# A change to a kernel

A Trainium2 kernel in raw Bass. Each change is traced through the code before it is run; then its result is given, and at the end why.

## The inputs

From the reference program:

~~~python
D_MODEL = 1024
BATCH = 1
SEQ = 256
DEPTH = 2
LRU_WIDTH = D_MODEL // 2
LRU_HEADS = 8
LRU_HEAD_DIM = LRU_WIDTH // LRU_HEADS
CONV_WIDTH = 4
LRU_C = 8.0
RWKV_WIDTH = D_MODEL // 2
RWKV_HEAD_DIM = 64
RWKV_HEADS = RWKV_WIDTH // RWKV_HEAD_DIM
DECAY_LORA = 64
AAA_LORA = 64
GATE_LORA = 128
RWKV_IN = 3 * RWKV_WIDTH + DECAY_LORA + AAA_LORA + GATE_LORA
EVEN_IN = 2 * LRU_WIDTH + RWKV_IN
GN_EPS = 64e-5
DIFF_HEAD_DIM = 64
DIFF_HEADS = D_MODEL // (2 * DIFF_HEAD_DIM)
DIFF_V_DIM = 2 * DIFF_HEAD_DIM
QKV_DIM = 2 * DIFF_HEADS * 2 * DIFF_HEAD_DIM + DIFF_HEADS * DIFF_V_DIM
ROPE_DIM = DIFF_HEAD_DIM // 4
ROPE_THETA = 500000.0
Q_BLOCK = 128
FFN_DIM = 2816
N_EXPERTS = 8
TOP_K = 2
EXPERT_DIM = 3584
RMS_EPS = 1e-6
F32 = jnp.float32
GRID_W = 64
CTX_LEN = 256
QBLK = 128
ROPE_THETA_2 = 10000.0
EPS = 1e-6
POOL_GROUPS = 4
POOL_CH = 64
POOL_DIM = POOL_GROUPS * POOL_CH
POOL_WINDOWS = (2, 4, 8, 16)
HEAD_DIM = 64
GQA_HEADS = 12
GQA_KV_HEADS = 4
MLA_HEADS = 8
MLA_V = 64
def setup_inputs(seed=0):
    out = dict(first_inputs(seed))
    for name, value in second_inputs(seed + 1).items():
        if name != "x":
            out[name + "_2"] = value
    return out
def setup_inputs(seed=0):
    import zlib
    import numpy as np
    out = dict(_drawn_inputs(seed))
    spreads = {}
    factors = {'e_gate_a_b': 8.0,
     'e_gate_x_b': 8.0,
     'e_k_k': 4.963,
     'e_k_a': 2.825,
     'e_gn_w': 3.714,
     'e_gn_b': 3.824,
     'o_k_norm': 3.162,
     'o_lambda_q1': 2.693,
     'o_subln': 3.998,
     'ctx_2': 3.295,
     'l0_ada_b_2': 4.057,
     'l0_norm_mix_2': 5.975,
     'l0_norm_ffn_2': 2.684,
     'l0_pool_scale_2': 5.824,
     'l0_q_gain_2': 8.0,
     'l0_k_gain_2': 8.0,
     'l1_ada_b_2': 4.533,
     'l1_norm_mix_2': 8.0,
     'l1_norm_ffn_2': 2.964,
     'l1_mla_q_a_gain_2': 8.0,
     'l1_mla_kv_a_gain_2': 8.0,
     'l1_mla_w_uq_2': 4.619,
     'l1_mla_q_gain_2': 8.0,
     'l1_mla_k_gain_2': 8.0,
     'l1_na_q_gain_2': 8.0,
     'l1_na_k_gain_2': 8.0,
     'l1_na_rpb_2': 40.765}
    for name, (base, spread) in spreads.items():
        noise = np.random.default_rng([zlib.crc32(name.encode()), seed]).standard_normal(out[name].shape)
        drawn = base * np.exp(spread * noise) if base else spread * noise
        out[name] = jnp.asarray(drawn.astype(out[name].dtype))
    for name, factor in factors.items():
        out[name] = (out[name] * factor).astype(out[name].dtype)
    return out
~~~

## The kernel

This version passes the check below. Parts that the changes do not touch are left out, as marked.

~~~python
import math
import numpy as np
import concourse.bass as bass
from concourse import mybir
from contextlib import ExitStack
P = 128
D = 1024
KD = D // P
T = 256
NT = T // P
F_FFN = 2816
N_EXP = 8
# ... lines 13 to 44 left out
N_STREAM = N_SLOTS_PADDED + N_EXP * NB_EXP
# ... lines 46 to 48 left out
CAP = P
MAX_VISITS = N_EXP + 3
VECS = [("e_ln_mix", 8), ("e_ln_ffn", 8), ("o_ln_mix", 8), ("o_ln_ffn", 8),
# ... lines 52 to 65 left out
CONSTS = [("ident", 128), ("headones", 128), ("ones", 128), ("mask4", 512), ("level", 6 * 128),
          ("scanmask", T), ("causal", 128), ("rope64", 2 * NT * 32), ("rope32", 2 * NT * 16),
          ("iota", 128), ("freq", 8)]
# ... lines 69 to 77 left out
def program(nc, x_in, ctx_in, pos_in, pack_in, const_in, band_in, bias_in, stream_in, out):
# ... lines 79 to 85 left out
    MUL, ADD, SUB, MAX, MIN = ALU.mult, ALU.add, ALU.subtract, ALU.max, ALU.min
    ctx = ExitStack()
    with ctx:
# ... lines 89 to 106 left out
        psum = ctx.enter_context(nc.psum_tensor("psum", [P, 8, 512], f32))
        sems = {}
        def sem(name):
            if name not in sems:
                sems[name] = ctx.enter_context(nc.semaphore(name))
            return sems[name]
# ... lines 113 to 124 left out
        def vec(name, i=0, n=1):
            o = PACK[name][0] + i
            return pack[:, o:o + n]
# ... lines 128 to 130 left out
        def cst(name):
            o, n = CONST[name]
            return const[:, o:o + n]
        ident = cst("ident")
        slot_of = [ring[:, r * SLOT:(r + 1) * SLOT] for r in range(RING)]
        x_tm = x[:, :].rearrange("p (j d) -> p j d", j=NT)
# ... lines 137 to 141 left out
        O_XN, O_HT, O_W = 0, 2048, 6144
        xn = ar(O_XN, 2048, "p (j d) -> p j d", j=NT)
        hT = ar(O_HT, 4096, "p (k t) -> p k t", k=KD)
# ... lines 145 to 165 left out
        roots, rooted = [0], [0]
        eps_col, eps_root = sm("eps_col", 1), sm("eps_root", 1)
        def inverse_root_dve(dve, ssq, width):
            n = ssq.shape[1]
            step(dve, dve.tensor_scalar(mean_sq[:, 0:n], ssq, 1.0 / width, 1e-6, MUL, ADD), "rms_in")
            rooted[0] += 1
            dve.wait_ge(sem("rms_out"), rooted[0])
# ... lines 173 to 175 left out
        def squares_act(act):
            act.activation(eps_root, eps_col, ACT.Sqrt)
            for j in range(NT):
# ... lines 179 to 181 left out
                act.activation(xn[:, j, :], x_tm[:, j, :], ACT.Square, accum_out=ss[:, j:j + 1]).then_inc(sem("x_squares"), 1)
        def tokens_root_act(act, n):
            act.wait_ge(sem("x_squares"), squares[0])
            act.activation(inv_rms[:, 0:n], ss[:, 0:n], ACT.Sqrt, scale=1.0 / D, bias=eps_col).then_inc(sem("rms_out"), 1)
        def tokens_root_dve(dve, n):
            rooted[0] += 1
            dve.wait_ge(sem("rms_out"), rooted[0])
            step(dve, dve.reciprocal(inv_rms[:, 0:n], inv_rms[:, 0:n]), "dve_step")
            return inv_rms[:, 0:n]
        def root_act(act, n):
# ... lines 192 to 198 stand in the diff
            n = NT if rstd_ctx is None else 2 * NT
            rstd = tokens_root_dve(dve, n) if rooted else inverse_root_dve(dve, ss[:, 0:n], D)
            if rstd_ctx is not None:
                step(dve, dve.tensor_copy(rstd_ctx, rstd[:, NT:2 * NT]), "dve_step")
            dve.tensor_scalar(xn[:, 0, :], src[:, 0, :], rstd[:, 0:1], None, MUL)
            step(dve, dve.tensor_scalar(xn[:, 1, :], src[:, 1, :], rstd[:, 1:2], None, MUL), "norm_xn")
            if meanwhile:
                meanwhile()
# ... lines 207 to 218 stand in the diff
        def rows_hi_act(act, k, gain, hi, name):
            for c in range(KD):
                if c % 2 == 0:
                    act.wait_ge(sem("norm_tr"), 4 * k + c // 2 + 1)
                ins = act.activation(hi[:, c, :], chunk_ps(c), ACT.Copy, scale=gain(c))
                if c % 4 == 3:
                    ins.then_inc(sem(name), 1)
        def rows_lo_dve(dve, src, gain, hi, lo, hi_name, hi0, lo_name, filler, rstd_ctx=None):
            rstd = tokens_root_dve(dve, NT if rstd_ctx is None else 2 * NT)
            dve.tensor_scalar(rows_tm[:, 0, :], src[:, 0, :], rstd[:, 0:1], None, MUL)
            step(dve, dve.tensor_scalar(rows_tm[:, 1, :], src[:, 1, :], rstd[:, 1:2], None, MUL), "norm_xn")
            if rstd_ctx is not None:
                step(dve, dve.tensor_copy(rstd_ctx, rstd[:, NT:2 * NT]), "dve_step")
            filler()
            for half in range(2):
                dve.wait_ge(sem(hi_name), hi0 + half + 1)
                for c in range(4 * half, 4 * half + 4):
                    ins = dve.scalar_tensor_tensor(lo[:, c, :], chunk_ps(c), gain(c), hi[:, c, :].bitcast(f32), MUL, SUB)
                if half or lo_name == "px_lo":
                    ins.then_inc(sem(lo_name), 1)
            dve.sem_inc(sem("norm_half"), 1)
            dve.sem_inc(sem("norm_hT"), 1)
        def ctx_squares_dve(dve):
            dve.wait_ge(sem("ctx_in"), 32)
            for j in range(NT):
                step(dve, dve.tensor_tensor_reduce(xn[:, j, :], xc_tm[:, j, :], xc_tm[:, j, :], 1.0, 0.0, MUL, ADD,
                                                   ss[:, NT + j:NT + j + 1]), "dve_step")
        def idle_pe(pe, n, bank=7):
            for _ in range(n):
                pe.matmul(psum[:, bank, :], ident, cst("mask4"), start=True, stop=True)
        def norm_pe(pe, k, xn=xn, bank=0):
            pe.wait_ge(sem("norm_xn"), k + 1)
            for c in range(KD):
                for j in range(NT):
                    ins = pe.transpose(psum[:, bank + c // 2, (c % 2) * T + j * P:(c % 2) * T + j * P + P],
                                       xn[:, j, c * P:(c + 1) * P], ident)
                if c % 2:
                    ins.then_inc(sem("norm_tr"), 1)
# ... lines 257 to 267 left out
        def place(ph, t0, b0, i, it):
            return (ph + i) % RING, it + (t0 + (ph + i) // RING), it * RING + (b0 + i)
# ... lines 270 to 286 left out
        def down_pe(pe, f, at, i, first, last, marks=False):
# ... lines 288 to 291 left out
            for j in range(tiles):
                for hf in range(2):
                    dst = psum[:, f["bank"] - 2 * tiles + 2 * j + hf, :]
                    hi, lo = [d[:, i % 4, hf * 512:(hf + 1) * 512] for d in (d_hi, d_lo)]
                    h_hi, h_lo = f["h_hi"][:, b, j * P:(j + 1) * P], f["h_lo"][:, b, j * P:(j + 1) * P]
                    pe.matmul(dst, h_hi, hi, start=first, stop=False)
# ... lines 298 to 302 left out
        def blocks_pe(pe, f, ph, t0, b0, nb, spread):
            def gu(i, it=0):
                gate_up_pe(pe, f, place(ph, t0, b0, i, it), i)
            def dn(i, it=0):
                down_pe(pe, f, place(ph, t0, b0, i, it), i, i == 0, i == nb - 1, i == nb - 1)
# ... lines 308 to 311 left out
            with pe.Fori(0, loops) as it:
# ... lines 313 to 337 left out
        def blocks_act(act, f, ph, t0, b0, nb):
            def at(i, it=0):
                return place(ph, t0, b0, i, it)
# ... lines 341 to 347 left out
            with act.Fori(0, loops) as it:
# ... lines 349 to 352 left out
        def split_dve(dve, f, at, i, first=0, end=3):
            r, turn, blk = at
            for part in range(first, end):
                o = part * D
                hi, lo = [w[:, i % 2, o:o + D] if part < 2 else d[:, i % 4, :] for w, d in ((w_hi, d_hi), (w_lo, d_lo))]
                dve.wait_ge(sem(f["name"] + "_w_hi"), blk * 3 + (part + 1))
                ins = dve.tensor_tensor(lo, slot_of[r][:, o:o + D], hi.bitcast(f32), SUB)
                if part == 1:
                    ins.then_inc(sem(f["name"] + "_w_lo"), 1)
                elif part == 2:
                    ins.then_inc(f["used"][r], 1)
# ... lines 364 to 373 left out
        def blocks_dve(dve, f, ph, t0, b0, nb, spread):
            def at(i, it=0):
                return place(ph, t0, b0, i, it)
            def stage(i, it=0):
                hidden_dve(dve, f, at(i, it), i)
                if i + 2 < nb:
                    split_dve(dve, f, at(i + 2, it), i + 2)
# ... lines 381 to 397 left out
        def ffn_act(act, k, q, name, gain=None):
# ... lines 399 to 402 left out
            else:
                act.wait_ge(sem("norm_tr"), 4 * k + 4)
# ... lines 405 to 411 left out
        def ffn_x_hi_act(act, f, cond, ready=None):
            for half in range(2):
                ks = slice(4 * half, 4 * half + 4)
                if ready:
                    act.wait_ge(sem(("norm_half", "norm_hT")[half]), ready)
                act.activation(f["x_hi"][:, ks, :], hT[:, ks, T * cond:T * cond + T], ACT.Copy).then_inc(sem("x_hi"), 1)
# ... lines 418 to 468 left out
                step(dve, dve.tensor_tensor(tmp[:, cols], src, scale_row[:, cols], MUL), "dve_step")
                src = tmp[:, cols]
            step(dve, dve.tensor_tensor(dst[:, j, cols], dst[:, j, cols], src, ADD), name)
        def add_tile_dve(dve, dst, j, src, scale_row=None, tmp=None):
            if scale_row is not None:
                step(dve, dve.tensor_tensor(tmp, src, scale_row, MUL), "dve_step")
                src = tmp
            step(dve, dve.tensor_tensor(dst[:, j, :], dst[:, j, :], src, ADD), "dve_step")
# ... lines 477 to 489 left out
        def ada_act(act):
            act.wait_ge(sem("head_in"), 32)
            act.activation(scT, vec("cond", 0, 16), ACT.Silu).then_inc(sem("ada_silu"), 1)
# ... lines 493 to 532 left out
                step(dve, dve.tensor_reduce(dst, parts_ps, AX.X, ADD), "dve_step")
            step(dve, dve.tensor_tensor(mod[l], mod[l], b, ADD), "dve_step")
# ... lines 535 to 539 left out
                    step(dve, dve.scalar_tensor_tensor(geff[:, o:o + 8], sc, 1.0, g, ADD, MUL), "dve_step")
# ... lines 541 to 614 left out
            def S(ins, name="dve_step"):
                step(dve, ins, name)
# ... lines 617 to 652 left out
            def S(ins, name="dve_step"):
                step(dve, ins, name)
# ... lines 655 to 689 left out
        def lru_act(act):
# ... lines 691 to 702 left out
            act.activation(u2, u1, ACT.Sigmoid, scale=2.0 * math.sqrt(2.0 / math.pi)).then_inc(sem("lru_act"), 1)
# ... lines 704 to 715 left out
            def S(ins, name="dve_step"):
                step(dve, ins, name)
# ... lines 718 to 759 left out
        def rwkv_in_act(act):
# ... lines 761 to 781 left out
            act.activation(t4, t4, ACT.Exp, scale=-1.0).then_inc(sem("rw_act"), 1)
# ... lines 783 to 984 left out
            def S(ins, name="dve_step"):
                step(dve, ins, name)
# ... lines 987 to 1014 left out
            def S(ins, name="dve_step"):
                step(dve, ins, name)
# ... lines 1017 to 1075 left out
            def S(ins, name="dve_step"):
                step(dve, ins, name)
# ... lines 1078 to 1161 left out
            step(dve, dve.tensor_tensor(sq, v, v, MUL), "dve_step")
            step(dve, dve.tensor_reduce(ssq, sq, AX.X, ADD), "dve_step")
            rstd = inverse_root_dve(dve, ssq, width)
            step(dve, dve.tensor_tensor(v, v, rstd.unsqueeze(2).to_broadcast([P, groups, width]), MUL), "dve_step")
            if gain is not None:
                step(dve, dve.tensor_tensor(v, v, gain.unsqueeze(1).to_broadcast([P, groups, width]), MUL), "dve_step")
        def rope_dve(dve, x1, x2, cos, sin, tmp, shape):
            a, b = tmp
            step(dve, dve.tensor_tensor(a, x1, sin, MUL), "dve_step")
            step(dve, dve.tensor_tensor(b, x2, sin, MUL), "dve_step")
            step(dve, dve.tensor_tensor(x1, x1, cos, MUL), "dve_step")
            step(dve, dve.tensor_tensor(x2, x2, cos, MUL), "dve_step")
            step(dve, dve.tensor_tensor(x1, x1, b, SUB), "dve_step")
            step(dve, dve.tensor_tensor(x2, x2, a, ADD), "dve_step")
# ... lines 1176 to 1199 left out
            def S(ins, name="dve_step"):
                step(dve, ins, name)
# ... lines 1202 to 1229 left out
        def diff_dve(dve):
            def S(ins, name="dve_step"):
                step(dve, ins, name)
# ... lines 1233 to 1235 left out
            for s in range(N_QKV):
                for i in next_pieces(qkv_split, s):
                    piece_dve(dve, qkv_split, i)
                if s in (2, 3, 5, 6):
# ... lines 1240 to 1247 left out
                    if j:
                        dve.sem_inc(sem("df_rope"), 1)
# ... lines 1250 to 1283 left out
        def diff_act(act):
# ... lines 1285 to 1292 left out
            def exps(n):
# ... lines 1294 to 1297 left out
                for i in range(2):
                    ins = act.activation(dP[:, u, i, 0:w], psum[:, b + i, 0:w], ACT.Exp, bias=d_mx[:, b + i:b + i + 1],
                                         scale=0.125, accum_out=d_rs[:, b + i:b + i + 1])
# ... lines 1301 to 1326 left out
            act.activation(hT[:, 0:4, 0:T], psum[:, 0:2, :].rearrange("p b (c t) -> p (b c) t", c=2), ACT.Copy, scale=subc)\
               .then_inc(sem("mix_fm_act"), 1)
        def diff_pe(pe):
# ... lines 1330 to 1342 left out
            def scores(n):
# ... lines 1344 to 1351 left out
                for i in range(2):
                    ins = pe.matmul(psum[:, b + i, w - P:w], ident, cst("causal"), start=False, stop=True)
# ... lines 1354 to 1388 left out
            out_proj_pe(pe, FIRST["o_out"], hT, range(NT))
        logit = sm("logit", 16)
        top = sm("top", 16)
        topf = sm("topf", 4)
# ... lines 1393 to 1395 left out
        topi = sb("topi", 16, u32)
# ... lines 1397 to 1399 left out
        pick = parts(7168, NT * CAP, "p (j s) -> p j s", j=NT)
# ... lines 1401 to 1405 left out
        gate_s, gate_t = sm("gate_s", 1), sm("gate_t", NT)
        before = ar(8960, P)
        NV = MAX_VISITS + 1
        sel, pos, wgt = [ar(9088 + 16 * i, 16, "p (e j) -> p e j", j=NT) for i in range(3)]
        vsel, vpos, vwgt = [ar(9152 + 2 * NV * i, 2 * NV) for i in range(3)]
        xe_hi, xe_lo = [parts(27648 + D * i, D, "p (k s) -> p k s", k=KD) for i in range(2)]
        AHEAD = 4
        GATHER_AT = 8
        experts = {"name": "moe", "ready": e_ready, "used": e_used, "ahead": AHEAD}
# ... lines 1415 to 1417 left out
        which = ar(10144, 24, "p (n e) -> p n e", e=N_EXP)
        which_tmp = ar(10168, 48, "p (n e) -> p n e", e=N_EXP)
# ... lines 1420 to 1424 left out
        def moe_more(eng):
            eng.wait_ge(sem("moe_plan"), 1)
            return eng.value_load(plan_i[0:1, 12:13], min_val=N_EXP - 1, max_val=MAX_VISITS - 1)
        def moe_count(eng):
            eng.wait_ge(sem("moe_plan"), 1)
            return eng.value_load(plan_i[0:1, 0:1], min_val=N_EXP, max_val=MAX_VISITS)
        def rows_hi(j, ks=slice(0, KD)):
            return row_parts[:, ks, T + j * P:T + (j + 1) * P]
        def moe_pick_rows_pe(pe, dst, k):
            for j in range(NT):
                pe.matmul(dst, rows_hi(j, k), pick[:, j, :], start=(j == 0), stop=False)
                ins = pe.matmul(dst, xn_lo[:, j, k * P:(k + 1) * P], pick[:, j, :], start=False, stop=(j == NT - 1))
            return ins
        def moe_gather_pe(pe, v):
            pe.wait_ge(sem("moe_pick"), v + 1)
            for half in range(2):
                for c in range(4):
                    k = 4 * half + c
                    ins = moe_pick_rows_pe(pe, psum[:, 6 + half, c * CAP:(c + 1) * CAP], k)
                ins.then_inc(sem("moe_gather"), 1)
        def moe_gate_up_pe(pe, at, i, wait_h=True, chunk=None, ctx_part=None):
# ... lines 1446 to 1456 left out
            if i in (2, 3):
                ins = pe.transpose(psum[:, 6 + b, 3 * P:4 * P], pick[:, i - 2, :].bitcast(f32), ident)
                if i == 2:
                    for j in range(NT):
                        ins = pe.matmul(psum[:, 6 + b, 2 * P:2 * P + 1], pick[:, j, :].bitcast(f32), gate_t[:, j:j + 1],
# ... lines 1462 to 1464 left out
            elif ctx_part is not None:
                c, j = ctx_part
                ins = pe.transpose(psum[:, 6 + b, 3 * P:4 * P], xn[:, j, c * P:(c + 1) * P], ident)
# ... lines 1468 to 1472 left out
        def moe_down_pe(pe, at, i):
# ... lines 1474 to 1479 left out
                hi, lo = [d[:, i % 4, hf * 512:(hf + 1) * 512] for d in (d_hi, d_lo)]
                pe.matmul(dst, eh_hi[:, b, :], hi, start=(i == 0), stop=False)
                pe.matmul(dst, eh_hi[:, b, :], lo, start=False, stop=False)
                ins = pe.matmul(dst, eh_lo[:, b, :], hi, start=False, stop=(i == NB_EXP - 1))
# ... lines 1484 to 1490 stand in the diff
                                    mat("router")[:, 8 * k:8 * k + 8], start=(k == 0), stop=(k == KD - 1))
            ins.then_inc(sem("moe_routed"), 1)
            def first_sum(j):
                for hf in range(2):
                    pe.matmul(psum[:, 2 * j + hf, :], ident, x_tm[:, j, hf * 512:(hf + 1) * 512],
                              start=True, stop=False)
            first_sum(0)
            pe.wait_ge(sem("moe_sel"), 1)
            pe.matmul(psum[:, 7, 0:8], before, sel[:, :, 0], start=True, stop=True)
            pe.matmul(psum[:, 7, 8:16], cst("ones"), sel[:, :, 0], start=True, stop=False)
            pe.matmul(psum[:, 7, 8:16], before, sel[:, :, 1], start=False, stop=True)
# ... lines 1502 to 1511 stand in the diff
            pe.wait_ge(sem("moe_gate"), 1)
            def visit(v, more):
                def at(i, it=0):
                    return place(0, v * G_EXP, v * NB_EXP, i, it)
                def step_pe(i, it=0, chunk=None, ctx_part=None):
                    if chunk == 0:
                        pe.wait_ge(sem("moe_pick"), v + 2)
                    if ctx_part == (0, 0):
                        pe.wait_ge(sem("ctx_xn"), 1)
                    moe_gate_up_pe(pe, at(i + 1, it), i + 1, True, chunk, ctx_part)
                    moe_transpose_pe(pe, at(i, it), i)
                    moe_down_pe(pe, at(i - 1, it), i - 1)
                flat = 15 if more else 19
                for i in range(1, flat):
                    step_pe(i, 0, chunk_at(i + 1) if more else None, None if more else ctx_part_at(i + 1))
                with pe.Fori(0, (NB_EXP - 1 - flat) // RING) as it:
                    for u in range(RING):
                        step_pe(flat + u, it)
                last = NB_EXP - 1
                moe_transpose_pe(pe, at(last), last)
                moe_down_pe(pe, at(last - 1), last - 1)
                moe_down_pe(pe, at(last), last)
                if more:
                    pe.wait_ge(sem("moe_xe"), v + 2)
                    moe_gate_up_pe(pe, at(NB_EXP), NB_EXP)
                pe.wait_ge(sem("moe_out_act"), 2 * v + 2)
                for j in range(NT):
                    for hf in range(2):
                        pe.matmul(psum[:, 2 * j + hf, :], giveT[:, j, :], oute_hi[:, hf, :], start=False, stop=False)
                pe.wait_ge(sem("moe_out_dve"), v + 1)
                for j in range(NT):
                    for hf in range(2):
                        ins = pe.matmul(psum[:, 2 * j + hf, :], giveT[:, j, :], oute_lo[hf], start=False,
                                        stop=not more)
                    if not more:
                        ins.then_inc(sem("moe_sum"), 1)
                if more:
                    moe_transpose_pe(pe, at(NB_EXP), NB_EXP)
                    moe_gate_up_pe(pe, at(NB_EXP + 1), NB_EXP + 1)
            moe_transpose_pe(pe, place(0, 0, 0, 0, 0), 0)
            with pe.Fori(0, n_more) as v:
                visit(v, True)
            visit(n_more, False)
        def moe_xe_act(act, v):
            act.wait_ge(sem("moe_gather"), 2 * v + 2)
            for dst in (xe, xe_hi):
                for c in range(4, 8):
                    ins = act.activation(dst[:, c, :], psum[:, 7, (c - 4) * CAP:(c - 3) * CAP], ACT.Copy,
                                         scale=vec("o_ln_ffn", c))
            ins.then_inc(sem("moe_xe_hi"), 1)
        def moe_silu_act(act, at, i):
            r, turn, blk = at
            act.wait_ge(sem("moe_gu"), blk + 1)
            act.activation(e_silu[:, i % 2, :], psum[:, 6 + i % 2, 0:FBLK], ACT.Silu).then_inc(sem("moe_silu"), 1)
        def moe_hi_act(act, at, i):
            r, turn, blk = at
# ... lines 1568 to 1574 stand in the diff
            split_act(act, experts, place(0, 0, 0, 0, 0), 0)
            act.wait_ge(sem("moe_top"), 1)
            act.activation(gts[:, 0:2], gts[:, 2:4], ACT.Exp).then_inc(sem("moe_exp"), 1)
            act.activation(junk[:, 0:2], cst("freq")[:, 0:2], ACT.Silu)
            n_more = moe_more(act)
            moe_xe_act(act, 0)
            split_act(act, experts, place(0, 0, 0, 1, 0), 1)
            def visit(v, more):
                def at(i, it=0):
                    return place(0, v * G_EXP, v * NB_EXP, i, it)
                def stage(i, it=0, chunk=None, ctx_part=None):
                    if ctx_part is not None:
                        c, j = ctx_part
                        act.wait_ge(sem("moe_gu"), at(i, it)[2] + 1)
                        act.activation(hT[:, c, T + j * P:T + j * P + P], psum[:, 6 + i % 2, 3 * P:4 * P], ACT.Identity,
                                       bias=mod[0][:, c, 1:2], scale=ge(0, 0, 1, c))
                    if chunk is not None:
# ... lines 1592 to 1599 stand in the diff
                flat = 18 if more else 22
                for i in range(flat):
                    stage(i, 0, chunk_at(i) if more else None, None if more else ctx_part_at(i))
                    if i == 20:
                        act.activation(l0_x[1][0], hT[:, :, T:2 * T], ACT.Copy).then_inc(sem("l0_x_hi"), 1)
                with act.Fori(0, (26 - flat) // RING) as it:
                    for u in range(RING):
                        stage(flat + u, it)
                for i in range(26, NB_EXP):
                    stage(i)
                if more:
                    act.activation(xe_hi, xe, ACT.Copy).then_inc(sem("moe_xe_hi"), 1)
                moe_hi_act(act, at(NB_EXP - 1), NB_EXP - 1)
                if more:
                    split_act(act, experts, at(NB_EXP + 1), NB_EXP + 1)
                act.wait_ge(sem("moe_dn"), v * NB_EXP + (NB_EXP + AHEAD))
                for hf in range(2):
                    act.activation(oute_hi[:, hf, :], psum[:, 4 + hf, :], ACT.Copy, scale=gate_s)\
                       .then_inc(sem("moe_out_act"), 1)
            with act.Fori(0, n_more) as v:
                visit(v, True)
# ... lines 1621 to 1642 stand in the diff
        def moe_hidden_dve(dve, at, i):
            r, turn, blk = at
            b = i % 2
            dve.wait_ge(sem("moe_silu"), blk + 1)
            if i in (2, 3):
# ... lines 1648 to 1651 left out
        def moe_lo_dve(dve, at, i):
            r, turn, blk = at
            b = i % 2
            dve.wait_ge(sem("moe_h_hi"), blk + 1)
            dve.tensor_tensor(eh_lo[:, b, :], psum[:, 6 + b, 2 * P:3 * P], eh_hi[:, b, :].bitcast(f32), SUB)\
               .then_inc(sem("moe_h"), 1)
        def moe_rows_lo_dve(dve, j):
            dve.wait_ge(sem("moe_rows_hi"), j + 1)
            hi = rows_hi(j).bitcast(f32)
            step(dve, dve.tensor_tensor(xn_lo[:, j, :].rearrange("p (k e) -> p k e", k=KD),
                                        xn[:, j, :].rearrange("p (k e) -> p k e", k=KD), hi, SUB), "dve_step")
        def moe_plan_dve(dve):
            def S(ins, name="dve_step"):
# ... lines 1665 to 1680 stand in the diff
                  "moe_sel" if j else "dve_step")
            for j in range(NT):
# ... lines 1683 to 1697 stand in the diff
            iota8 = cst("iota")[:, 0:N_EXP]
            dve.wait_ge(sem("moe_exp"), 1)
            S(dve.tensor_scalar(gts[:, 2:4], gts[:, 0:2], 1.0, None, ADD))
            S(dve.reciprocal(gts[:, 2:4], gts[:, 2:4]))
            S(dve.tensor_tensor(gts[:, 0:2], gts[:, 0:2], gts[:, 2:4], MUL))
            for j in range(NT):
                S(dve.tensor_scalar(oneh, iota8, topf[:, 2 * j + 1:2 * j + 2], gts[:, j:j + 1], ALU.is_equal, MUL))
                S(dve.tensor_scalar(wgt[:, :, j], iota8, topf[:, 2 * j:2 * j + 1], gts[:, 2 + j:3 + j],
# ... lines 1706 to 1712 stand in the diff
            iota8 = cst("iota")[:, 0:N_EXP]
            extra = MAX_VISITS - N_EXP
            S(dve.tensor_tensor(rank, rank, over, SUB))
            for n in range(extra):
                S(dve.scalar_tensor_tensor(which[:, n, :], rank, float(n), over, ALU.is_equal, MUL))
            S(dve.tensor_tensor(which_tmp[:, 0:extra, :], which, iota8.unsqueeze(1).to_broadcast([P, extra, N_EXP]), MUL))
# ... lines 1719 to 1725 stand in the diff
            extra = MAX_VISITS - N_EXP
            for dst, src in pairs:
                for j in range(NT):
                    S(dve.tensor_tensor(which_tmp[:, extra * j:extra * (j + 1), :], which,
                                        src[:, :, j].unsqueeze(1).to_broadcast([P, extra, N_EXP]), MUL))
                S(dve.tensor_reduce(dst[:, 2 * N_EXP:2 * MAX_VISITS].rearrange("p (n j) -> p j n", j=NT),
                                    which_tmp.rearrange("p (j n) e -> p j n e", j=NT), AX.X, ADD))
            if dst is vwgt:
                S(dve.tensor_scalar(vpos[:, 2 * N_EXP:2 * MAX_VISITS], vpos[:, 2 * N_EXP:2 * MAX_VISITS], -float(CAP),
# ... lines 1735 to 1752 stand in the diff
                for i in range(18):
                    stage(i)
                    if i == 1 and not more:
# ... lines 1756 to 1764 stand in the diff
                for i in range(26, NB_EXP):
                    stage(i)
                    if i == 26 and not more:
                        l0_lo_dve(dve, 1, slice(0, KD), 1)
                if more:
                    dve.wait_ge(sem("moe_xe_hi"), v + 2)
                    dve.tensor_tensor(xe_lo, xe, xe_hi.bitcast(f32), SUB).then_inc(sem("moe_xe"), 1)
                moe_lo_dve(dve, at(NB_EXP - 1), NB_EXP - 1)
                if more:
                    split_dve(dve, experts, at(NB_EXP + 1), NB_EXP + 1)
                for hf in range(2):
                    dve.wait_ge(sem("moe_out_act"), 2 * v + (hf + 1))
# ... lines 1777 to 1783 stand in the diff
            for j in range(NT):
                dve.wait_ge(sem("moe_sum"), j + 1)
                step(dve, dve.tensor_copy(x_tm[:, j, :], psum[:, 2 * j:2 * j + 2, :].rearrange("p b n -> p (b n)")),
                     "moe_x")
            l0_piece_dve(dve, 1)
# ... lines 1789 to 1794 left out
        def spread_out_dve(dve, q, dst, bank=6):
            dve.wait_ge(sem("spread_ps"), q + 1)
            step(dve, dve.tensor_copy(dst, psum[:, bank:bank + 2, :].rearrange("p b n -> p (b n)")), "spread_ev")
        def spread_dve(dve, q, layer, idx, cond, dst, diag, bank=6):
            spread_diag_dve(dve, layer, idx, cond, diag)
            spread_out_dve(dve, q, dst, bank)
        def spread_pe(pe, q, diag, bank=6):
            pe.wait_ge(sem("spread_diag"), q + 1)
            for b in range(2):
                ins = pe.matmul(psum[:, bank + b, :], cst("ones"), diag[:, 512 * b:512 * b + 512], start=True, stop=True)
# ... lines 1805 to 1852 left out
        def attn_act(act, units, probs, pT, scale):
            u0 = at_n["act"]
            at_n["act"] += len(units)
            def exps(n):
# ... lines 1857 to 1860 left out
                for i in range(2):
                    ins = act.activation(probs[:, b, i, 0:keys], psum[:, 2 * b + i, 0:keys], ACT.Exp,
                                         bias=at_mx[:, 2 * b + i:2 * b + i + 1], scale=scale,
# ... lines 1864 to 1885 left out
        def attn_dve(dve, units, probs, scale):
            u0 = at_n["dve"]
            at_n["dve"] += len(units)
            def S(ins, name="dve_step"):
                step(dve, ins, name)
            def maxima(n):
# ... lines 1892 to 1894 left out
                S(dve.tensor_scalar(at_mx[:, b:b + 2], at_mx[:, b:b + 2], -scale, None, MUL), "at_max")
# ... lines 1896 to 2057 left out
        def l0_act(act):
# ... lines 2059 to 2069 left out
            for half, ready in ((slice(0, 4), "norm_half"), (slice(4, 8), "norm_hT")):
                act.wait_ge(sem(ready), 5)
                act.activation(l0_x[0][0][:, half, :], hT[:, half, 0:T], ACT.Copy).then_inc(sem("l0_x_hi"), 1)
# ... lines 2073 to 2095 left out
        def l0_heads_dve(dve, q):
            def S(ins, name="dve_step"):
                step(dve, ins, name)
# ... lines 2099 to 2113 left out
            dve.sem_inc(sem("l0_heads"), 1)
        def l0_dve(dve):
            def S(ins, name="dve_step"):
                step(dve, ins, name)
# ... lines 2118 to 2159 left out
            dve.sem_inc(sem("x_sum"), 1)
# ... lines 2161 to 2223 left out
        def pair_act(act):
            split_act(act, swiglu, pair_at(0), 0)
            root_act(act, NT)
            act.wait_ge(sem("norm_tr"), 24)
# ... lines 2228 to 2230 left out
            for i in range(N_PAIR):
# ... lines 2232 to 2237 left out
                if turn:
                    n, c = turn
                    act.wait_ge(sem("pair_tr"), KD * n + c + 1)
                    dst, gain, shift = ((ctx_fm[:, c, :], ge(1, 0, 1, c), mod[1][:, c, 1:2]) if n else
# ... lines 2242 to 2264 left out
        def pair_dve(dve):
            for i in range(N_PAIR):
                half = i // NB_FFN
                hidden_dve(dve, swiglu, pair_at(i), i)
                if i == NB_FFN:
# ... lines 2270 to 2272 left out
                    dve.sem_inc(sem("pair_sum"), 1)
# ... lines 2274 to 2384 left out
        def l1_kv_pe(pe, t):
# ... lines 2386 to 2393 left out
            if t == 3:
                pe.sem_inc(w_used[n % RING], 1)
# ... lines 2396 to 2402 left out
        def l1_q_pe(pe, j, bank):
# ... lines 2404 to 2410 left out
            if j:
                pe.sem_inc(w_used[n % RING], 1)
# ... lines 2413 to 2499 left out
        def l1_act(act):
# ... lines 2501 to 2511 left out
            for half, ready in ((slice(0, 4), "norm_half"), (slice(4, 8), "norm_hT")):
                act.wait_ge(sem(ready), 7)
                act.activation(l1_x[0][0][:, half, :], hT[:, half, 0:T], ACT.Copy).then_inc(sem("px_hi"), 1)
# ... lines 2515 to 2550 left out
            act.activation(mqT[0:96], psum[0:96, 0:4, :].rearrange("p b (h t) -> p (b h) t", h=2), ACT.Copy,
                           scale=96.0 ** -0.5).then_inc(sem("l1_act"), 1)
# ... lines 2553 to 2562 left out
            def S(ins, name="dve_step"):
                step(dve, ins, name)
# ... lines 2565 to 2571 left out
        def l1_dve(dve):
            def S(ins, name="dve_step"):
                step(dve, ins, name)
# ... lines 2575 to 2589 left out
            for j in range(NT):
                add_tile_dve(dve, x_tm, j, psum[:, 2 * j:2 * j + 2, :].rearrange("p b n -> p (b n)"), fB, ftmp)
                dve.sem_inc(sem("x_sum"), 1)
# ... lines 2593 to 2605 left out
            dve.sem_inc(sem("l1_dve"), 1)
# ... lines 2607 to 2614 left out
            dve.sem_inc(sem("l1_dve"), 1)
# ... lines 2616 to 2620 left out
            for c in range(3):
                S(dve.tensor_scalar(cqT[:, c, :], psum[:, 2 + c // 2, (c % 2) * T:(c % 2) * T + T],
                                    vec("l1_mla_q_a_gain_2", c), None, MUL), "l1_dve" if c == 2 else "dve_step")
# ... lines 2624 to 2629 left out
            dve.sem_inc(sem("l1_dve"), 1)
# ... lines 2631 to 2636 left out
            dve.sem_inc(sem("l1_dve"), 1)
            dve.wait_ge(sem("l1_ev"), 8)
            l1_rows_dve(dve, columns(0, C_NK, 8, 64), scratch(8, 64), 64, "l1_na_k_gain_2")
            dve.sem_inc(sem("l1_dve"), 1)
# ... lines 2641 to 2645 left out
        def _(sp):
# ... lines 2647 to 2658 left out
            with sp.Fori(1, min(G_MOE, g_end)) as g:
# ... lines 2660 to 2665 left out
            with sp.Fori(1, (N_EXP - 1) * G_EXP) as g:
# ... lines 2667 to 2671 left out
            with sp.Fori(N_EXP - 1, n_visits) as v:
                expert = sp.value_load(plan_i[0:1, bass.ds(v + 1, 1)], min_val=0, max_val=N_EXP - 1)
                with sp.Fori(0, G_EXP) as g:
# ... lines 2675 to 2683 left out
            with sp.Fori(G_MOE + 1, g0) as g:
# ... lines 2685 to 2690 left out
            with sp.Fori(g0 + 2, g_end) as g:
# ... lines 2692 to 2699 left out
        def _(pe):
# ... lines 2701 to 2714 left out
            idle_pe(pe, 6)
            ffn_pe(pe, 0, "e_ffn")
            idle_pe(pe, 4)
            norm_pe(pe, 2, rows_tm)
            idle_pe(pe, 4)
            diff_pe(pe)
            idle_pe(pe, 3, 5)
# ... lines 2722 to 2726 left out
            idle_pe(pe, 4, 5)
            norm_pe(pe, 7)
            idle_pe(pe, 7)
            gated_ffn_pe(pe, 5, 3, "l1_ffn")
        @block.scalar
        def _(act):
# ... lines 2733 to 2735 left out
            act.activation(lexp, lz, ACT.Exp, scale=-1.0).then_inc(sem("lru_act"), 1)
# ... lines 2737 to 2748 left out
            ffn_act(act, 1, 0, "e_ffn", lambda c: vec("e_ln_ffn", c))
# ... lines 2750 to 2762 left out
        def _(dve):
            dve.wait_ge(sem("x_in"), 16)
            norm_dve(dve, 0, x_tm, lambda c: vec("e_ln_mix", c), None, 0, lambda: dve.wait_ge(sem("head_in"), 32))
# ... lines 2766 to 2777 left out
                first_split_dve(dve, "e_ffn", 0)
            rows_lo_dve(dve, x_tm, lambda c: vec("e_ln_ffn", c), x_hi, x_lo, "x_hi", 0, "x_lo", ahead, ctx_rstd)
            ffn_dve(dve, 0, "e_ffn", None, lambda: ada_mods_dve(dve, 0))
            add_tokens(dve, 0, x_tm)
            rows_lo_dve(dve, x_tm, lambda c: vec("o_ln_mix", c), x_hi, x_lo, "px_hi", 0, "px_lo",
# ... lines 2783 to 2789 stand in the diff
            l0_dve(dve)
            pair_dve(dve)
            l1_dve(dve)
            gated_ffn_dve(dve, 5, 7, 3, 1, 0, x_tm, "l1_ffn")
def constants():
# ... lines 2795 to 2801 left out
    put("ones", np.ones((P, P)))
# ... lines 2803 to 2813 left out
    put("iota", np.broadcast_to(np.arange(P)[None], (P, P)))
# ... lines 2815 to 2818 left out
        src = np.arange(T)[:, None]
# ... lines 2820 to 2824 left out
def packed(i):
# ... lines 2826 to 2839 left out
    mats = {**gate, "w2a2": np.concatenate([i["e_w2"][0], i["e_a2"][0]], 0), "g2": i["e_g2"][0],
            "router": i["o_router"][0].reshape(KD, P, N_EXP).transpose(1, 0, 2), "pool_w": pool}
# ... lines 2842 to 2848 left out
def stream(i):
    w = np.zeros((N_STREAM, P, SLOT), np.float32)
    def columns(n0, m, widths, nk):
        at = 0
# ... lines 2853 to 2880 left out
    for e in range(N_EXP):
# ... lines 2882 to 2925 left out
~~~

## The check

Each version is built for the chip and then run in the instruction-level simulator with its race detector on. The run must end, and the outputs must be finite and agree with the reference within bounds. A version can fail by a data race, a semaphore race, a deadlock, NaN or inf, wrong values, a read of memory that it has not written, or a refusal by the build. The simulator fills memory that was never written with NaN and refuses most reads of bytes that still belong to an earlier tile.

## Change 1, to the kernel above

~~~diff
--- before.py
+++ after.py
@@ -192,7 +192,7 @@
             roots[0] += 1
             act.wait_ge(sem("rms_in"), roots[0])
             act.activation(inv_rms[:, 0:n], mean_sq[:, 0:n], ACT.Sqrt).then_inc(sem("rms_out"), 1)
-        def norm_dve(dve, k, src, gain, shift, off, meanwhile=None, summed=False, xn=xn, rstd_ctx=None, bank=0, rooted=False):
+        def norm_dve(dve, k, src, gain, shift, off, meanwhile=None, summed=False, xn=xn, rstd_ctx=None, bank=0, rooted=False, shared=False):
             for j in range(0 if summed or rooted else NT):
                 step(dve, dve.tensor_tensor_reduce(xn[:, j, :], src[:, j, :], src[:, j, :], 1.0, 0.0, MUL, ADD,
                                                    ss[:, j:j + 1]), "dve_step")
@@ -207,12 +207,16 @@
             for c in range(KD):
                 if c % 2 == 0:
                     dve.wait_ge(sem("norm_tr"), 4 * k + c // 2 + 1)
+                if shared and c % 4 > 1:
+                    continue
                 src_ps = psum[:, bank + c // 2, (c % 2) * T:(c % 2) * T + T]
                 ins = dve.tensor_scalar(hT[:, c, off:off + T], src_ps, gain(c), shift(c) if shift else None, MUL,
                                         *([ADD] if shift else []))
                 if c == KD // 2 - 1:
                     ins.then_inc(sem("norm_half"), 1)
             step(dve, ins, "norm_hT")
+            if shared:
+                dve.sem_inc(sem("norm_half"), 1)
         rows_tm = ar(O_HT, 2048, "p (j d) -> p j d", j=NT)
         def chunk_ps(c):
             return psum[:, c // 2, (c % 2) * T:(c % 2) * T + T]
@@ -1484,7 +1488,9 @@
             ins.then_inc(sem("moe_dn"), 1)
         def moe_pe(pe):
             pe.sem_inc(sem("moe_dn"), AHEAD)
+            idle_pe(pe, 3, 5)
             pe.wait_ge(sem("norm_hT"), 4)
+            pe.wait_ge(sem("norm_act"), 1)
             for j in range(NT):
                 for k in range(KD):
                     ins = pe.matmul(psum[:, 6, 8 * j:8 * j + 8], hT[:, k, j * P:(j + 1) * P],
@@ -1502,10 +1508,9 @@
             for j in range(NT):
                 ins = pe.matmul(psum[:, 7, 16:24], cst("ones"), sel[:, :, j], start=(j == 0), stop=(j == NT - 1))
             ins.then_inc(sem("moe_routed"), 1)
+            moe_gather_pe(pe, 0)
             first_sum(1)
             n_more = moe_more(pe)
-            moe_gather_pe(pe, 0)
-            idle_pe(pe, 4, 4)
             pe.wait_ge(sem("moe_xe"), 1)
             for i in range(2):
                 moe_gate_up_pe(pe, place(0, 0, 0, i, 0), i, False)
@@ -1568,7 +1573,13 @@
             act.wait_ge(sem("moe_tr"), blk + 1)
             act.activation(eh_hi[:, i % 2, :], psum[:, 6 + i % 2, 2 * P:3 * P], ACT.Copy).then_inc(sem("moe_h_hi"), 1)
         def moe_act(act):
-            act.wait_ge(sem("norm_xn"), 4)
+            for c in range(KD):
+                if c % 4 < 2:
+                    continue
+                if c % 2 == 0:
+                    act.wait_ge(sem("norm_tr"), 4 * 3 + c // 2 + 1)
+                ins = act.activation(hT[:, c, 0:T], chunk_ps(c), ACT.Copy, scale=vec("o_ln_ffn", c))
+            ins.then_inc(sem("norm_act"), 1)
             for j in range(NT):
                 act.activation(rows_hi(j), xn[:, j, :].rearrange("p (k e) -> p k e", k=KD), ACT.Copy)\
                    .then_inc(sem("moe_rows_hi"), 1)
@@ -1592,8 +1603,10 @@
                         act.wait_ge(sem("moe_gu"), at(i, it)[2] + 1)
                         act.activation(xe[:, chunk, :], psum[:, 6 + i % 2, 3 * P:4 * P], ACT.Copy,
                                        scale=vec("o_ln_ffn", chunk))
+                    if i == 1:
+                        moe_hi_act(act, at(0, it), 0)
                     moe_silu_act(act, at(i, it), i)
-                    if i:
+                    if i > 1:
                         moe_hi_act(act, at(i - 1, it), i - 1)
                     if i + 2 < NB_EXP or more and i + 2 == NB_EXP:
                         split_act(act, experts, at(i + 2, it), i + 2)
@@ -1621,22 +1634,19 @@
             visit(n_more, False)
         def visit_col(v, j):
             return bass.ds(v * NT + j, 1) if not isinstance(v, int) else slice(v * NT + j, v * NT + j + 1)
-        def moe_gate_dve(dve, v):
-            for j in range(NT):
-                ins = dve.tensor_scalar(gate_t[:, j:j + 1], cst("ones")[:, 0:1], vwgt[:, visit_col(v, j)], None, MUL)
-            return ins
-        def moe_pick_dve(dve, v):
-            for j in range(NT):
-                at = visit_col(v, j)
-                ins = dve.tensor_scalar(pick[:, j, :], cst("iota"), vpos[:, at], vsel[:, at], ALU.is_equal, MUL)
-            ins.then_inc(sem("moe_pick"), 1)
+        def moe_gate_dve(dve, v, j):
+            return dve.tensor_scalar(gate_t[:, j:j + 1], cst("ones")[:, 0:1], vwgt[:, visit_col(v, j)], None, MUL)
+        def moe_pick_dve(dve, v, j):
+            at = visit_col(v, j)
+            ins = dve.tensor_scalar(pick[:, j, :], cst("iota"), vpos[:, at], vsel[:, at], ALU.is_equal, MUL)
+            if j + 1 == NT:
+                ins.then_inc(sem("moe_pick"), 1)
         def moe_xe_dve(dve, v):
             dve.wait_ge(sem("moe_gather"), 2 * v + 1)
             gain = vec("o_ln_ffn", 0, 4).unsqueeze(2).to_broadcast([P, 4, CAP])
             for dst in (xe, xe_hi):
                 ins = dve.tensor_tensor(dst[:, 0:4, :], psum[:, 6, :].rearrange("p (c s) -> p c s", c=4), gain, MUL)
             ins.then_inc(sem("moe_xe_own"), 1)
-            moe_more_visits_dve(dve)
             dve.wait_ge(sem("moe_xe_own"), v + 1)
             dve.wait_ge(sem("moe_xe_hi"), v + 1)
             dve.tensor_tensor(xe_lo, xe, xe_hi.bitcast(f32), SUB).then_inc(sem("moe_xe"), 1)
@@ -1665,16 +1675,17 @@
                 step(dve, ins, name)
             iota8 = cst("iota")[:, 0:N_EXP]
             S(dve.tensor_scalar(before, cst("causal"), 0.0, None, ALU.is_lt))
-            split_dve(dve, experts, place(0, 0, 0, 0, 0), 0)
-            moe_rows_lo_dve(dve, 0)
             for dst in (vsel, vpos, vwgt):
                 S(dve.memset(dst[:, 2 * N_EXP:2 * NV], 0.0))
+            split_dve(dve, experts, place(0, 0, 0, 0, 0), 0, 0, 2)
+            moe_rows_lo_dve(dve, 0)
             dve.wait_ge(sem("moe_routed"), 1)
             S(dve.tensor_copy(logit, psum[:, 6, 0:16]))
             for j in range(NT):
                 S(dve.max(top[:, 8 * j:8 * j + 8], logit[:, 8 * j:8 * j + 8]))
                 S(dve.max_index(topi[:, 8 * j:8 * j + 8], top[:, 8 * j:8 * j + 8], logit[:, 8 * j:8 * j + 8]))
-                S(dve.tensor_copy(topf[:, 2 * j:2 * j + 2], topi[:, 8 * j:8 * j + 2]))
+            S(dve.tensor_copy(topf.rearrange("p (j e) -> p j e", j=NT),
+                              topi[:, :].rearrange("p (j e) -> p j e", j=NT)[:, :, 0:2]))
             for j in range(NT):
                 S(dve.tensor_scalar(oneh, iota8, topf[:, 2 * j:2 * j + 1], None, ALU.is_equal))
                 S(dve.scalar_tensor_tensor(sel[:, :, j], iota8, topf[:, 2 * j + 1:2 * j + 2], oneh, ALU.is_equal, MAX),
@@ -1683,15 +1694,18 @@
                 S(dve.tensor_tensor(gts[:, 2 + j:3 + j], top[:, 8 * j + 1:8 * j + 2], top[:, 8 * j:8 * j + 1], SUB),
                   "moe_top" if j else "dve_step")
             S(dve.tensor_copy(vsel[:, 0:2 * N_EXP], sel.rearrange("p e j -> p (e j)")))
+            split_dve(dve, experts, place(0, 0, 0, 0, 0), 0, 2, 3)
+            dve.wait_ge(sem("moe_routed"), 2)
+            S(dve.tensor_copy(pos.rearrange("p e j -> p j e"), psum[:, 7, 0:16].rearrange("p (j e) -> p j e", j=NT)))
+            S(dve.tensor_copy(vpos[:, 0:2 * N_EXP], pos.rearrange("p e j -> p (e j)")))
             moe_rows_lo_dve(dve, 1)
-            dve.wait_ge(sem("moe_routed"), 2)
+            for j in range(NT):
+                moe_pick_dve(dve, 0, j)
             S(dve.tensor_scalar(over, psum[:, 7, 16:24], float(CAP), None, ALU.is_gt))
             S(dve.tensor_tensor_scan(rank, cst("ones")[:, 0:N_EXP], over, 0.0, MUL, ADD))
             for n, base in ((0, N_EXP), (12, N_EXP - 1)):
                 S(dve.tensor_scalar(plan_f[:, n:n + 1], rank[:, 7:8], float(base), None, ADD))
                 S(dve.tensor_copy(plan_i[:, n:n + 1], plan_f[:, n:n + 1]), "moe_plan" if n else "dve_step")
-            S(dve.tensor_copy(pos.rearrange("p e j -> p j e"), psum[:, 7, 0:16].rearrange("p (j e) -> p j e", j=NT)))
-            S(dve.tensor_copy(vpos[:, 0:2 * N_EXP], pos.rearrange("p e j -> p (e j)")))
         def moe_weights_dve(dve):
             def S(ins, name="dve_step"):
                 step(dve, ins, name)
@@ -1706,7 +1720,8 @@
                                     ALU.is_equal, MUL))
                 S(dve.tensor_tensor(wgt[:, :, j], wgt[:, :, j], oneh, ADD))
             S(dve.tensor_copy(vwgt[:, 0:2 * N_EXP], wgt.rearrange("p e j -> p (e j)")))
-            moe_gate_dve(dve, 0).then_inc(sem("moe_gate"), 1)
+            moe_gate_dve(dve, 0, 0)
+            moe_gate_dve(dve, 0, 1).then_inc(sem("moe_gate"), 1)
         def moe_more_visits_dve(dve):
             def S(ins, name="dve_step"):
                 step(dve, ins, name)
@@ -1719,7 +1734,6 @@
             S(dve.tensor_reduce(plan_f[:, 9:9 + extra], which_tmp[:, 0:extra, :], AX.X, ADD))
             S(dve.tensor_copy(plan_f[:, 1:9], iota8))
             S(dve.tensor_copy(plan_i[:, 1:12], plan_f[:, 1:12]), "moe_plan")
-            moe_more_values_dve(dve, ((vsel, sel),))
         def moe_more_values_dve(dve, pairs):
             def S(ins, name="dve_step"):
                 step(dve, ins, name)
@@ -1735,18 +1749,17 @@
                                     None, ADD))
         def moe_dve(dve):
             moe_plan_dve(dve)
-            n_more = moe_more(dve)
-            moe_pick_dve(dve, 0)
             moe_weights_dve(dve)
             moe_xe_dve(dve, 0)
             split_dve(dve, experts, place(0, 0, 0, 1, 0), 1)
-            moe_more_values_dve(dve, ((vpos, pos), (vwgt, wgt)))
-            def visit(v, more):
+            def visit(v, more, first=False):
                 def at(i, it=0):
                     return place(0, v * G_EXP, v * NB_EXP, i, it)
                 def stage(i, it=0):
+                    if i == 1:
+                        moe_lo_dve(dve, at(0, it), 0)
                     moe_hidden_dve(dve, at(i, it), i)
-                    if i:
+                    if i > 1:
                         moe_lo_dve(dve, at(i - 1, it), i - 1)
                     if i + 2 < NB_EXP or more and i + 2 == NB_EXP:
                         split_dve(dve, experts, at(i + 2, it), i + 2)
@@ -1756,9 +1769,14 @@
                         for j in range(NT):
                             ins = dve.tensor_scalar(xn[:, j, :], xc_tm[:, j, :], ctx_rstd[:, j:j + 1], None, MUL)
                         ins.then_inc(sem("ctx_xn"), 1)
-                    if i == 3 and more:
-                        moe_gate_dve(dve, v + 1)
-                        moe_pick_dve(dve, v + 1)
+                    if more and i in (3, 4):
+                        moe_pick_dve(dve, v + 1, i - 3)
+                    if more and i in (5, 6):
+                        moe_gate_dve(dve, v + 1, i - 5)
+                    if first and i == 6:
+                        moe_more_visits_dve(dve)
+                    if first and i == 8:
+                        moe_more_values_dve(dve, ((vsel, sel), (vpos, pos), (vwgt, wgt)))
                 with dve.Fori(0, 2) as it:
                     for u in range(RING):
                         stage(18 + u, it)
@@ -1777,7 +1795,9 @@
                     ins = dve.scalar_tensor_tensor(oute_lo[hf], psum[:, 4 + hf, :].rearrange("p (k t) -> p k t", k=2), gate_s,
                                                    oute_hi[:, hf, :].bitcast(f32).rearrange("p (k t) -> p k t", k=2), MUL, SUB)
                 ins.then_inc(sem("moe_out_dve"), 1)
-            with dve.Fori(0, n_more) as v:
+            visit(0, True, True)
+            n_more = moe_more(dve)
+            with dve.Fori(1, n_more) as v:
                 visit(v, True)
             visit(n_more, False)
             l0_piece_dve(dve, 0)
@@ -2783,7 +2803,7 @@
                         lambda: first_pieces_dve(dve, qkv_split, 0, 1))
             dve.wait_ge(sem("ctx_in"), 32)
             diff_dve(dve)
-            norm_dve(dve, 3, x_tm, lambda c: vec("o_ln_ffn", c), None, 0, None, rooted=True)
+            norm_dve(dve, 3, x_tm, lambda c: vec("o_ln_ffn", c), None, 0, None, rooted=True, shared=True)
             moe_dve(dve)
             norm_dve(dve, 4, x_tm, lambda c: ge(0, 0, 0, c), lambda c: mod[0][:, c, 0:1], 0,
                      lambda: [l0_piece_dve(dve, i) for i in (2, 3)], True, l0_xn)
~~~

### Trace

1. Inventory of the diff, in its order.
- `norm_dve` gains `shared`: chunks with `c % 4 > 1` are skipped, and `norm_half` is raised by a `sem_inc` at the end. It touches hT, PSUM banks 0-3, `norm_half` and `norm_hT`.
- `moe_pe` start: `idle_pe(pe, 3, 5)` on bank 5, and a new wait `norm_act` >= 1.
- `moe_pe` middle: `moe_gather_pe(pe, 0)` moves ahead of `first_sum(1)` and `moe_more(pe)`; `idle_pe(pe, 4, 4)` goes. Banks 6, 7, 2, 3 and 4.
- `moe_act` start: the wait on `norm_xn` is replaced by the activations of chunks 2, 3, 6, 7 into hT, with `norm_act`.
- ACT stage: at i == 1 `moe_hi_act(0)` comes before the silu.
- `moe_gate_dve` and `moe_pick_dve` take one j; `moe_more_visits_dve` leaves `moe_xe_dve`.
- `moe_plan_dve`: memsets moved, the first split is cut into two, `topf` is copied once, pos/vpos and pick move before `over`. topi, topf, vpos, pick, banks 6 and 7, `moe_pick`, `moe_plan`.
- `moe_weights_dve`, `moe_more_visits_dve` and `moe_dve`: gates per j, visit 0 peeled, more-visit work at stages 6 and 8. gate_t, vsel, vpos, vwgt, plan_i.
- The call of norm 3 gets `shared=True`.

2. Shared normalisation. VectorE handles c = 0, 1, 4, 5, in banks c // 2 = 0 and 2. ScalarE handles c = 2, 3, 6, 7, in banks 1 and 3. Do the two engines meet in one bank, which the Trainium skill's PSUM page reports as `PSUM_COLLISION`? No, the banks are disjoint. ScalarE waits for `norm_tr` 12 + 1 + 1 = 14 and then 16, matching `4 * k + c // 2 + 1` with k = 3. The last hT write carries `norm_act`, and PE waits for it together with `norm_hT` 4 before it reads hT. `chunk_ps(c)` equals `src_ps` at bank 0. The skipped c = 3 would have raised `norm_half`; the new `sem_inc` supplies that count after the `norm_hT` step. The gain is the same vector, and no shift was given.

3. The dropped `norm_xn` wait on ScalarE. Does `rows_hi` read xn before it is written? ScalarE has seen `norm_tr` 16, which PE raises only after `pe.wait_ge(sem("norm_xn"), k + 1)` with k = 3. That is the old threshold of 4, so the order is kept.

4. Logits and top. The one copy into `topf.rearrange("p (j e) -> p j e", j=NT)` reads topi columns 0-1 and 8-9, and fills topf 0-3. Those are the elements of the two old copies, with shapes [128, 2, 2] on both sides, and SBUF on both. The split of block 0 into parts 0-1 and then part 2 raises `_w_lo` at part 1 and `used` at part 2, once each.

5. PE between routing and gather. Its second routing group writes bank 7: columns 0:8, 8:16 and 16:24, the last with `ones` and `sel[:, :, j]`, ending in the second `moe_routed`. Next it now runs `moe_gather_pe(pe, 0)`: `pe.wait_ge(sem("moe_pick"), v + 1)`, threshold 1; half 0 writes bank 6 in four column blocks of 128; half 1 writes `psum[:, 7, c * CAP:(c + 1) * CAP]`, with c = 0 covering columns 0:128. No further wait stands between the halves.

6. VectorE over the same interval. After `moe_routed` 2 it copies `psum[:, 7, 0:16]` to pos, copies vpos, splits rows 1, then calls `moe_pick_dve(dve, 0, 0)` and `(0, 1)`. The j = 1 instruction has `ins.then_inc(sem("moe_pick"), 1)`. Only after that comes `S(dve.tensor_scalar(over, psum[:, 7, 16:24], float(CAP), None, ALU.is_gt))`.

7. Question: is the read of bank 7 columns 16:24 ordered before the gather's write of bank 7? The read of columns 0:16 is, because it stands before the pick and is stepped. The read into `over` is after the increment that releases PE. A semaphore value of 1 proves that the pick finished and nothing about the instruction behind it. PE's next waits after `moe_gather_pe` are `moe_more` and `moe_xe`, both too late to cover the write.

8. Could the old protection remain elsewhere? Formerly PE executed `n_more = moe_more(pe)`, a wait on `moe_plan` 1, before the gather. `moe_plan` is raised by the copy to plan_i column 12, which depends through stepped instructions on rank and over. VectorE also called `moe_pick_dve` only after `moe_plan_dve`. Both covers are moved away. The half-0 matmuls give time, but no order. The first half-1 matmul uses `start=True` on columns 0:128, which contain 16:24, and touches all 128 partitions. This is an unordered TensorE write and VectorE read of the same bytes. If the read lost, `over` could also be wrong.

9. Gather operands otherwise. rows_hi for j = 0, 1 is covered by the `moe_rows_hi` waits of the two `moe_rows_lo_dve` calls, both before the pick. Bank 6's logits are copied under a step before `moe_sel`, which PE awaited. Bank 6 is clean.

10. Stage 1 reordering. ScalarE waits for `moe_tr` 1 before silu 1. PE's transpose of block 0 needs hidden 0, which needs silu 0, already issued. VectorE's lo 0 waits for that `moe_h_hi`. PE waits for `moe_gate` first, and VectorE raises it in `moe_weights_dve` before the visits. No cycle appears.

11. Peeled visit. For v = 0, picks for visit 1 are written at stages 3 and 4, after hidden 3. The pick transposes stand in `moe_gate_up_pe` at i = 2 and 3, ahead of the silu that hidden 3 awaits, so both old picks have been read. gate_t is rewritten at 5 and 6, after its i == 2 reader; its next reader sits behind `moe_xe`, raised at the end of the visit by a later VectorE instruction. `n_more` is at least 7, so peeling one visit and looping from 1 keeps the count. The stepped helpers run in straight-line code.

12. plan_i. Columns 1:12 are now written at stage 6, columns 0 and 12 earlier. The `moe_plan` readers at threshold 1 read columns 0 and 12 only. SyncE's wait before it reads expert columns lies in left-out lines, so that ordering cannot be judged here.

13. Weighing. Steps 2-4, 9, 10 and 11 close. The fault is in steps 7 and 8: the read for `over` follows the `moe_pick` increment that lets PE overwrite bank 7. The missing order is there on every schedule, and it comes at the first gather, before any visit. A race detector should report PE's gather into bank 7 against VectorE's `over` read. The forecast is a data race on PSUM.

Verdict before the run: it fails with a data race (chance of passing: 4 in 100).

### Result

The version failed with a data race.

~~~text
PsumBankConflict: PSUM bank conflict (core 0): PE WRITE(psum) and the earlier DVE READ(psum) both use PSUM bank 7, partitions 0-31, and nothing orders them: the earlier instruction is DVE instruction #654 and engine PE is only synchronized with DVE instructions through #653.
Prior Instruction I-14799 : DVE TensorScalarPtr out=[dt.float32@small_set+528:[[768, 128], [1, 8]]] in=[dt.float32@psum_set+3600:[[4096, 128], [1, 8]], 128] op0=AluOpType.is_gt reverse0=False op1=AluOpType.bypass reverse1=False apply_transpose=False is_tensor_scalar_addr=False is_scalar_tensor_tensor=False is_tensor_tensor_scan=False negate_second_output=False  update:S[dve_step]++1
Current Instruction I-3389 :  PE Matmult out=[dt.float32@psum_set+3584:[[4096, 128], [1, 128]]] in=[dt.float32r@r_mid_set+1024:[[4096, 128], [1, 128]], dt.float32r@r_low_set+4352:[[6144, 128], [1, 128]]] start_tensor_calc=True stop_tensor_calc=False tile_size=(128, 128) tile_position=(0, 0) 
~~~

## Trying a fix

Steps 7 and 8 found this. DVE instruction #654 is the `is_gt` read for `over`, at byte 3600, bank 7 column 16; PE's write I-3389 starts at 3584, column 0, synchronized only through #653. The stepped read must precede the picks that release PE.

~~~diff
--- before.py
+++ after.py
@@ -1699,8 +1699,8 @@
             S(dve.tensor_copy(pos.rearrange("p e j -> p j e"), psum[:, 7, 0:16].rearrange("p (j e) -> p j e", j=NT)))
             S(dve.tensor_copy(vpos[:, 0:2 * N_EXP], pos.rearrange("p e j -> p (e j)")))
+            S(dve.tensor_scalar(over, psum[:, 7, 16:24], float(CAP), None, ALU.is_gt))
             moe_rows_lo_dve(dve, 1)
             for j in range(NT):
                 moe_pick_dve(dve, 0, j)
-            S(dve.tensor_scalar(over, psum[:, 7, 16:24], float(CAP), None, ALU.is_gt))
             S(dve.tensor_tensor_scan(rank, cst("ones")[:, 0:N_EXP], over, 0.0, MUL, ADD))
             for n, base in ((0, N_EXP), (12, N_EXP - 1)):
~~~

All reads of bank 7 by VectorE now finish before `moe_pick` reaches 1, so PE's gather follows them, and the early gather stays. No semaphore count changes, and `rank` still follows `over`. The remaining risk lies in what the first fault hid: the later writes of `plan_i` columns 1:12 and of `which` during visit 0, whose other users stand partly in left-out lines. A pass is likely. Chance of passing: 82 in 100.

The patched version passed the check.

The run confirms that reading `over` ahead of the picks cures the fault and keeps the early gather; the patched version was not run on a chip. It gives up the `over` read's overlap with the gather. "at byte 3600" is wrong: 7*512 + 16 counts fp32 elements. "the picks" is too wide: only j = 1 raises `moe_pick`. "All reads of bank 7" is too wide: `moe_lo_dve` reads it later for odd blocks.

## Why change 1 failed

The rule comes from the message and the PSUM page of the Trainium skill: accesses by two engines to one bank and quadrant need a semaphore order, and an increment that is waited for orders only the work finished before it. Before the change, PE's wait on `moe_plan` and the picks' place after `moe_plan_dve` gave it. On a chip the values in `over` could be wrong if the two accesses meet.

The trace in hindsight. The forecast was right, and steps 7 and 8 decided it.

Step 12 left one doubt, SyncE's wait before it reads the expert columns, because those lines are left out. The patched version keeps the same stage 6 placement and ran without a report, so the simulator's check is met there. Step 11's placing of the pick transposes rests on a function body that is partly left out. Neither touches the fault, and no second fault was claimed or shown.

To carry over. When one engine's access to PSUM is moved ahead of a wait, or another engine's increment is moved ahead of other work, list every read and write of the same bank and quadrant that the other engine issues behind the increment that now releases the access, other columns of the bank included. Each of them needs an order from some other semaphore wait, or a place before the increment, with the increment attached to a compute instruction or standing behind a wait that covers the access.
